# A change to a kernel

A Trainium2 kernel in raw Bass. Each change is traced through the code before it is run; then its result is given, and at the end why.

## The inputs

From the reference program:

~~~python
D_MODEL = 2048
BATCH = 1
SEQ = 128
DEPTH = 1
DEC_BATCH = 1
DEC_SEQ = 512
PAST_LEN = 256
GRID_W = 64
N_HEADS = 16
Q_LORA = 512
KV_LORA = 256
D_NOPE = 128
D_ROPE = 64
D_V = 128
ROPE_FREQS = D_ROPE // 4
ROPE_BASE = 10000.0
Q_BLOCK = 128
GM_WIDTH = 2048
GM_GROUPS = 8
GM_GC = GM_WIDTH // GM_GROUPS
CHUNK = 128
N_EXPERTS = 16
D_FF_EXPERT = D_MODEL // 2
EC_FACTOR = 2
IN_SPLITS = (Q_LORA, KV_LORA, D_ROPE, GM_WIDTH, GM_WIDTH, D_MODEL, D_MODEL)
IN_WIDTH = sum(IN_SPLITS)
EPS = 1e-6
kernel_name = "hybrid_mla_gmlp_ec_diffusion_step"
_drawn_inputs = setup_inputs
def setup_inputs(seed: int = 0) -> dict:
    key = jax.random.key(seed)
    ks = jax.random.split(key, 32)
    f = jnp.float32
    nrm = lambda k, shape, s: jax.random.normal(k, shape, f) * s
    L, D, H = DEPTH, D_MODEL, N_HEADS
    return {
        'x_prompt': nrm(ks[0], (BATCH, SEQ, D), 1.0),
        'x_sample': nrm(ks[1], (DEC_BATCH, DEC_SEQ, D), 1.0),
        'c': nrm(ks[2], (DEC_BATCH, D), 1.0),
        'cache_ckv': nrm(ks[3], (DEC_BATCH, L, PAST_LEN, KV_LORA), 1.0),
        'cache_krope': nrm(ks[4], (DEC_BATCH, L, PAST_LEN, D_ROPE), 1.0),
        'c_ctx': nrm(ks[5], (D,), 1.0),
        'g_attn': 1.0 + nrm(ks[6], (L, D), 0.02),
        'g_ffn': 1.0 + nrm(ks[7], (L, D), 0.02),
        'w_ada': nrm(ks[8], (L, D, 6 * D), 0.5 * D ** -0.5),
        'b_ada': nrm(ks[9], (L, 6 * D), 0.02),
        'w_in': nrm(ks[10], (L, D, IN_WIDTH), D ** -0.5),
        'g_qa': 1.0 + nrm(ks[11], (L, Q_LORA), 0.02),
        'w_qb': nrm(ks[12], (L, Q_LORA, H * (D_NOPE + D_ROPE)), Q_LORA ** -0.5),
        'g_kv': 1.0 + nrm(ks[13], (L, KV_LORA), 0.02),
        'w_uk': nrm(ks[14], (L, KV_LORA, H, D_NOPE), KV_LORA ** -0.5),
        'w_uv': nrm(ks[15], (L, KV_LORA, H, D_V), KV_LORA ** -0.5),
        'w_o_mla': nrm(ks[16], (L, H * D_V, D), (H * D_V) ** -0.5),
        'g_sgu': 1.0 + nrm(ks[17], (L, GM_WIDTH), 0.02),
        'w_s': nrm(ks[18], (L, GM_GROUPS, CHUNK, CHUNK), CHUNK ** -0.5),
        'b_s': 1.0 + nrm(ks[19], (L, GM_GROUPS, CHUNK), 0.02),
        'w_o_gm': nrm(ks[20], (L, GM_WIDTH, D), GM_WIDTH ** -0.5),
        'w_out': nrm(ks[21], (L, D, D), D ** -0.5),
        'w_router': nrm(ks[22], (L, D, N_EXPERTS), D ** -0.5),
        'w_e1': nrm(ks[23], (L, N_EXPERTS, D, D_FF_EXPERT), D ** -0.5),
        'w_e3': nrm(ks[24], (L, N_EXPERTS, D, D_FF_EXPERT), D ** -0.5),
        'w_e2': nrm(ks[25], (L, N_EXPERTS, D_FF_EXPERT, D), D_FF_EXPERT ** -0.5),
        'g_final': 1.0 + nrm(ks[26], (D,), 0.02),
    }
def setup_inputs(seed=0):
    import zlib
    import numpy as np
    out = dict(_drawn_inputs(seed))
    spreads = {}
    factors = {'cache_ckv': 8.0,
     'cache_krope': 8.0,
     'g_attn': 2.893,
     'g_ffn': 8.0,
     'g_qa': 8.0,
     'w_qb': 2.703,
     'g_kv': 2.708,
     'w_uk': 3.105,
     'g_sgu': 8.0,
     'b_s': 8.0,
     'g_final': 2.896}
    for name, (base, spread) in spreads.items():
        noise = np.random.default_rng([zlib.crc32(name.encode()), seed]).standard_normal(out[name].shape)
        drawn = base * np.exp(spread * noise) if base else spread * noise
        out[name] = __import__('jax').numpy.asarray(drawn.astype(out[name].dtype))
    for name, factor in factors.items():
        out[name] = (out[name] * factor).astype(out[name].dtype)
    return out
~~~

## The kernel

This version passes the check below. Parts that the changes do not touch are left out, as marked.

~~~python
from contextlib import ExitStack
import numpy as np
import concourse.bass as bass
from concourse import mybir
ALU = mybir.AluOpType
ACT = mybir.ActivationFunctionType
AX = mybir.AxisListType
F32 = mybir.dt.float32
F32R = mybir.dt.float32r
U32 = mybir.dt.uint32
P = 128
D = 2048
KT = D // P
N_CTX, N_LAT = 128, 512
N_TOK = N_CTX + N_LAT
TT = N_TOK // P
# ... lines 17 to 24 left out
EXPERTS, D_FF = 16, D // 2
CAP_LAT, CAP_CTX = 2 * N_LAT // EXPERTS, 2 * N_CTX // EXPERTS
SLOTS = CAP_LAT + CAP_CTX
NC = 512
KG = 4
PIECE = KG * NC
EPS = 1e-6
# ... lines 32 to 41 left out
        self.hi, self.split, self.used = sem(f"{name}_hi"), sem(f"{name}_split"), sem(f"{name}_used")
        self.n_stage, self.n_w = n_stage, n_w
class Map:
    def __init__(self, nc, at):
        self.nc, self.at = nc, at
    def new(self, name, shape, dtype):
        size = 4 * int(np.prod(shape[1:]))
        t = self.nc.alloc_sbuf_tensor_at(name, list(shape), dtype, offset=self.at)
        self.at += (size + 31) // 32 * 32
        assert self.at <= SBUF_TO, (name, self.at)
        return t
def phase_semaphores(ctx, nc):
    made = []
    def release():
        nc.clear_and_free_semaphores(made)
        nc.all_engine_barrier()
    ctx.callback(release)
    def sem(name):
        made.append(nc.alloc_semaphore(name))
        return made[-1]
    return sem
# ... lines 63 to 75 left out
    return pe.matmul(out, x_lo, w_hi, start=False, stop=last)
def pool_wait(pool, sem, value, passed):
    pool.wait_ge(sem, value)
    pool.sem_inc(passed, 1)
def x_tile(I, t):
    return I["x_prompt"][0] if t == 0 else I["x_sample"][0, bass.ts(t - 1, P), :]
def dense_piece(pe, st, n, g, wslot, W, x_hi, x_lo, acc, acc_ready, acc_free, evacuated, width=NC):
# ... lines 83 to 99 left out
def phase_front(nc, M, I, W, O):
    m = Map(nc, M.phase_at)
    hT_at = m.at
    M.hT_hi = m.new("hT_hi", [P, KT, N_TOK], F32R)
    M.hT_lo = m.new("hT_lo", [P, KT, N_TOK], F32R)
    M.hT_end = m.at
# ... lines 106 to 110 left out
    square = raw.new("x_square", [P, D], F32)
# ... lines 112 to 115 left out
    M.qk_at = m.at
# ... lines 117 to 132 left out
    M.qaT_hi, M.qaT_lo = (m.new(f"qaT_{h}", [P, KG, N_TOK], F32R) for h in ("hi", "lo"))
    m.at = kr_at
    M.krT_hi, M.krT_lo = (m.new(f"krT_{h}", [P, N_KEY], F32R) for h in ("hi", "lo"))
# ... lines 136 to 141 left out
    m.at = kr_at + 2 * 4 * N_KEY
# ... lines 143 to 150 left out
    st = m.new("x_stats", [P, 4, TT], F32)
# ... lines 152 to 165 left out
    with ExitStack() as ctx:
        sem = phase_semaphores(ctx, nc)
        ps = [ctx.enter_context(nc.psum_tensor(f"i_ps{b}", [P, NC], F32)) for b in range(8)]
        ident0, ident_ok, pack_in, c_sil, c_zero, c_ok, one0, one_ok = (
            sem(n) for n in ("ident0", "ident_ok", "pack_in", "c_sil", "c_zero", "c_ok", "one0", "one_ok"))
        x_in = [sem(f"x_in{b}") for b in range(3)]
        x_sq, x_var, x_std, x_inv, x_hat, x_tr, ev_act, ev_dve = (
# ... lines 173 to 185 left out
        q_sq, q_var, q_std, q_inv, q_hat, q_tr, q_hi, q_lo = (sem(f"q_{n}") for n in ("sq", "var", "std", "inv", "hat", "tr", "hi", "lo"))
        k_sq, k_var, k_std, k_inv, k_hat, k_tr, k_hi, k_lo = (sem(f"k_{n}") for n in ("sq", "var", "std", "inv", "hat", "tr", "hi", "lo"))
        rot_part, rot = sem("k_rot_part"), sem("k_rot")
        g_sq, g_sum, g_var, g_std, g_inv, g_hat, g_mm, g_mix, g_tr, g_ev = (
            sem(f"gm_{n}") for n in ("sq", "sum", "var", "std", "inv", "hat", "mm", "mix", "tr", "ev"))
        block = ctx.enter_context(nc.Block())
# ... lines 192 to 201 left out
        def _(sp):
            def load_x(t):
                if t >= 3:
                    sp.wait_ge(x_tr, 4 * (t - 2))
                sp.dma_start(x_row[t % 3][:], x_tile(I, t)).then_inc(x_in[t % 3], 16)
# ... lines 207 to 244 left out
        def _(pool):
# ... lines 246 to 335 left out
        def _(act):
# ... lines 337 to 348 left out
            def rows(g):
# ... lines 350 to 404 left out
            def root(var, std, stats):
                act.wait_ge(var, 1)
                act.activation(stats[:, 2, :], stats[:, 1, :], ACT.Sqrt).then_inc(std, 1)
# ... lines 408 to 441 left out
        def _(dve):
# ... lines 443 to 497 left out
            def squares(done, n, src, dst):
                if n:
                    dve.wait_ge(done, n)
                dve.scalar_tensor_tensor(junk[:, 0:src.shape[-1]], src, 1.0, src, ALU.mult, ALU.mult, accum_out=dst).then_inc(done, 1)
# ... lines 502 to 612 left out
        def _(pe):
# ... lines 614 to 752 left out
def phase_heads(nc, M, I, W):
# ... lines 754 to 777 left out
    with ExitStack() as ctx:
        sem = phase_semaphores(ctx, nc)
        pair = [ctx.enter_context(nc.psum_tensor(f"h_ps{b}", [P, 2, NC], F32)) for b in range(4)]
# ... lines 781 to 788 left out
        block = ctx.enter_context(nc.Block())
# ... lines 790 to 808 left out
        def _(sp):
# ... lines 810 to 830 left out
        def _(pool):
            pool.dma_start(ckvT_hi[:], M.kvT_hi_d[:, 0:2, :]).then_inc(kv_in, 16)
            pool.dma_start(ckvT_lo[:], M.kvT_lo_d[:, 0:2, :]).then_inc(kv_in, 16)
            pool.wait_ge(kv_in, 32)
        @block.scalar
        def _(act):
# ... lines 837 to 908 left out
        def _(dve):
            lo = lambda out, src, hi: dve.tensor_tensor(out, src, hi.bitcast(F32), ALU.subtract)
# ... lines 911 to 919 left out
            def rotate(j):
# ... lines 921 to 925 left out
                dst = rot[j // 2 % 2]
# ... lines 927 to 1005 left out
        def _(pe):
# ... lines 1007 to 1049 left out
            def scores(a, u):
# ... lines 1051 to 1064 left out
                rows = bass.ts(u + 1, P)
# ... lines 1066 to 1116 left out
def phase_projects(nc, M, I, W):
    m = Map(nc, M.phase_at)
    x_hi, x_lo = (m.new(f"xT_{h}", [P, KT, N_TOK], F32R) for h in ("hi", "lo"))
# ... lines 1120 to 1123 left out
    rows = Map(nc, W.lo_at + 8 * PIECE)
# ... lines 1125 to 1129 left out
    M.shift_logit = m.new("shift_logit", [P, 2, EXPERTS], F32)
    M.squares = m.new("x_squares", [P, D // NC, TT], F32)
    M.logitT = m.new("logitT", [EXPERTS, N_TOK], F32)
    res_tmp, junk, xg_T, g_row = (more[:, t, :] for t in range(4))
# ... lines 1134 to 1140 left out
    M.xg = [[wide(first_xg[:, i, t, :]) for t in range(TT)] for i in range(2)]
    M.xg.append([wide(third_xg[:, t, :] if t < 4 else more[:, t, :]) for t in range(TT)])
    M.xg.append([by_j(last_xg, t) for t in range(TT)])
    N_CH = D // NC
    GM, MLA, OUT = range(3)
# ... lines 1146 to 1149 left out
    with ExitStack() as ctx:
        new = phase_semaphores(ctx, nc)
        sem = lambda n: new(f"proj_{n}")
        ps = [ctx.enter_context(nc.psum_tensor(f"p_ps{b}", [P, NC], F32)) for b in range(8)]
        w_in, w_h, w_split, w_used = [sem(f"w_in{b}") for b in range(4)], sem("w_hi"), sem("w_split"), sem("w_used")
        x_in, x_h, x_l = [sem("x_in0"), sem("x_in1")], sem("x_hi"), sem("x_lo")
# ... lines 1156 to 1164 left out
        block = ctx.enter_context(nc.Block())
# ... lines 1166 to 1179 left out
        def _(sp):
# ... lines 1181 to 1184 left out
            def load_x(s, g):
                if x_at(s, g) >= 2:
                    sp.wait_ge(x_l, x_at(s, g) - 1)
                if s == OUT:
                    for b in range(2):
                        sp.wait_ge(turn_out[b], 16 * ((TT * (g + 1) + 1 - b) // 2))
                src = XT[s].rearrange("(g j p) n -> g p j n", g=KG, j=KG)[g]
                sp.dma_start(x_raw[:, g % 2], src).then_inc(x_in[g % 2], 16)
# ... lines 1193 to 1213 left out
        def _(pool):
            tile = lambda ap, t, i, c0=0: ap[bass.ts(t, P), c0 + i * NC:c0 + (i + 1) * NC]
            def load(s, i, t):
                if s == OUT:
                    pool.dma_start(side[:, t, :], x_tile(I, t)[:, bass.ts(i, NC)]).then_inc(side_in[t], 16)
                else:
                    pool.dma_start(side[:, t, :], tile(M.acts, t, i, 3 * D if s == GM else 2 * D)).then_inc(side_in[t], 16)
                    if s == MLA:
                        pool.dma_start(more[:, t, :], tile(M.ma, t, i)).then_inc(side_in[t], 16)
# ... lines 1223 to 1232 left out
            for c in range(3 * N_CH):
                s, i = c // N_CH, c % N_CH
                for t in range(TT):
# ... lines 1236 to 1241 left out
                    elif s != MLA:
                        dst = M.ma if s == GM else M.xn
# ... lines 1244 to 1264 left out
        def _(act):
# ... lines 1266 to 1287 left out
            def square(i, t):
# ... lines 1289 to 1293 left out
                act.activation(junk, side[:, t, :], ACT.Square, accum_out=M.squares[:, i, t:t + 1]).then_inc(sq_ok, 1)
            def xg_turned(i, t):
                n = TT * i + t
                act.wait_ge(xg_tr, n + 1)
                if i < N_CH - 1:
                    if n:
                        act.wait_ge(logit, n)
                    dst, src = wide(xg_T), ps[5]
                else:
                    dst, src = by_j(last_T, t), ps[t]
                act.activation(dst, wide(src[:]), ACT.Copy).then_inc(xg_ev, 1)
            weights(0)
            act.wait_ge(x_in[0], 16)
# ... lines 1307 to 1336 left out
        def _(dve):
            sub = lambda out, src, hi: dve.tensor_tensor(out, src, hi.bitcast(F32), ALU.subtract)
            def weights(n):
                dve.wait_ge(w_h, n + 1)
                sub(W.lo[:, n % 2, :], stage(n), W.hi[:, n % 2, :]).then_inc(w_split, 1)
            def x_part(s, g):
                dve.wait_ge(x_h, x_at(s, g))
                sub(x_lo[:, KG * g:KG * g + KG, :], x_raw[:, g % 2], x_hi[:, KG * g:KG * g + KG, :]).then_inc(x_l, 1)
# ... lines 1345 to 1349 left out
            def gains(i):
                dve.wait_ge(gain_in, 48 * (i + 1))
                for r in range(2):
                    dve.scalar_tensor_tensor(gain[:, r, :], gain[:, r, :], 1.0, g_row, ALU.add, ALU.mult).then_inc(gain_ok, 1)
            def gained(i, t):
# ... lines 1355 to 1361 left out
                dve.tensor_tensor(M.xg[i][t], wide(side[:, t, :]), wide(gain[:, min(t, 1), :]), ALU.mult).then_inc(xg_ok, 1)
            def shift_products():
# ... lines 1364 to 1366 left out
                for r in range(2):
                    dve.tensor_tensor(shift_w[:, :, r, :], w_rp[:], shift_c[:, r, :].rearrange("p (k e) -> p k e", e=1).to_broadcast((P, KT, EXPERTS)),
                                      ALU.mult).then_inc(shift_mul, 1)
# ... lines 1370 to 1379 left out
            def combine(s, i):
# ... lines 1381 to 1383 left out
                for t in range(TT):
                    wait_acc(dve, s, i, t)
                    dve.wait_ge(side_in[t], 16 * (c + 1 if s == GM else 2 * c + 2 - N_CH if s == MLA else c + 1 + N_CH))
                    if s == OUT:
                        if i + t:
                            dve.wait_ge(res, TT * c + t)
                        dve.tensor_tensor(res_tmp, ps[t][:], gate[:, min(t, 1), :], ALU.mult).then_inc(acc_free, 1)
                        dve.wait_ge(acc_free, TT * c + t + 1)
                        dve.tensor_tensor(side[:, t, :], side[:, t, :], res_tmp, ALU.add).then_inc(res, 1)
                        if i == N_CH - 1:
                            gained(i, t)
                    elif s == MLA:
                        dve.tensor_tensor(side[:, t, :], ps[t][:], side[:, t, :], ALU.mult).then_inc(acc_free, 1)
                        dve.wait_ge(acc_free, TT * c + t + 1)
                        dve.tensor_tensor(more[:, t, :], side[:, t, :], more[:, t, :], ALU.add).then_inc(res, 1)
                    else:
                        dve.tensor_tensor(side[:, t, :], ps[t][:], side[:, t, :], ALU.mult).then_inc(acc_free, 1)
# ... lines 1401 to 1403 left out
            for k in range(KG):
                dve.wait_ge(first_h, k + 1)
                sub(x_lo[:, k, :], x_raw[:, 0, k, :], x_hi[:, k, :]).then_inc(first_l, 1)
# ... lines 1407 to 1443 left out
        def _(pe):
# ... lines 1445 to 1518 left out
                        route(i, TT - 1)
                if c == chunk(OUT, 0) and g == 3:
                    sum_shift()
            for t in range(TT):
                turn_xg(N_CH - 1, t)
# ... lines 1524 to 1530 stand in the diff
    X_END = 4 * KT * N_TOK
    m = Map(nc, M.phase_at)
    h_row = [m.new(f"h_row{b}", [P, D], F32) for b in range(3)]
    shift = m.new("shift2_rows", [P, 2, D], F32)
    assert m.at <= M.phase_at + X_END
    m = Map(nc, M.phase_at)
    xg = m.new("xg", [SLOTS, D], F32)
    xT_hi, xT_lo = (m.new(f"xgT_{h}", [P, KT, SLOTS], F32R) for h in ("hi", "lo"))
    sil = m.new("silu_a", [SLOTS, D_FF], F32)
    hid = m.new("hidden", [SLOTS, D_FF], F32)
    HK = D_FF // P
    hT_hi, hT_lo = (m.new(f"hiddenT_{h}", [P, HK, SLOTS], F32R) for h in ("hi", "lo"))
# ... lines 1543 to 1550 left out
    m = Map(nc, M.phase_at + 2 * X_END + X_END // 4 * 3)
    gates = m.new("gates", [SLOTS, EXPERTS], F32)
    rows = m.new("rows", [SLOTS, EXPERTS], U32)
    cur_g = m.new("rows_gather", [SLOTS, 1], U32)
    cur_s = m.new("rows_scatter", [SLOTS, 1], U32)
    cur_gate = m.new("gate_now", [SLOTS, 1], F32)
    st = m.new("r_stats", [P, 4, TT], F32)
    sm = m.new("r_softmax", [P, 4, TT], F32)
    logits = m.new("r_logits", [P, TT, EXPERTS], F32)
    aff = m.new("r_aff", [P, TT, EXPERTS], F32)
    affT = m.new("r_affT", [EXPERTS, N_TOK], F32)
    val = m.new("r_val", [EXPERTS, SLOTS], F32)
# ... lines 1563 to 1570 stand in the diff
        s = Stream(sem, "ew", NS, NW)
        gathered, scattered = M.pool_sem("gathered"), M.pool_sem("scattered")
        idx_g, idx_s, passed, y_free, gate_in = sem("idx_g"), sem("idx_s"), sem("e_passed"), sem("y_free"), sem("gate2_in")
        x_tr, x_hi, x_lo, sil_ok, hid_ok, h_tr, h_hi, h_lo, y_ev = (
            sem(f"e_{n}") for n in ("x_tr", "x_hi", "x_lo", "sil_ok", "hid_ok", "h_tr", "h_hi", "h_lo", "y_ev"))
        sum2, var, std, inv, scaled = (sem(f"r_{n}") for n in ("sum2", "var", "std", "inv", "scaled"))
# ... lines 1577 to 1582 stand in the diff
        @block.sync
        def _(sp):
            def load(n, slot, src):
                load_piece(sp, s, n, slot, stage(slot), src)
            def first(e, n, j0):
                for which in range(2):
                    for q in range(PB):
                        load(n + PB * which + q, (j0 + PB * which + q) % NS, E13[which][e, q])
            def last(e, n, j0):
                for c in range(2):
                    for q in range(PB // 2):
                        load(n + 4 * c + q, (j0 + 4 * c + q) % NS, E2[e, c, q])
            for r in range(2):
                sp.dma_start(shift[:, r, :], M.mod[r:r + 1, 3 * D:4 * D].to_broadcast((P, D))).then_inc(shift_in, 16)
            for q in range(PB):
                load(q, q, E13[0][0, q])
            sp.wait_ge(scaled, 4 * TT)
            for a, b, r in ((0, CAP_LAT, 1), (CAP_LAT, SLOTS, 0)):
# ... lines 1601 to 1610 stand in the diff
            pool.sem_inc(x_tr, 3)
            def gather(e):
                pool_wait(pool, x_tr, 3 * e + 3, passed)
                pool.tensor_copy(cur_g[:], rows[:, bass.ds(e, 1)]).then_inc(idx_g, 1)
                pool_wait(pool, idx_g, e + 1, passed)
                pool.indirect_dma_start(out=xg[:], out_offset=None, in_=M.h2,
                                        in_offset=bass.IndirectOffsetOnAxis(ap=cur_g[:, 0:1], axis=0)).then_inc(gathered, 16)
            def scatter(e):
                pool.tensor_copy(cur_s[:], rows[:, bass.ds(e, 1)]).then_inc(idx_s, 1)
                pool.tensor_copy(cur_gate[:], gates[:, bass.ds(e, 1)]).then_inc(idx_s, 1)
                pool_wait(pool, idx_s, 2 * e + 2, passed)
                pool_wait(pool, y_ev, 2 * e + 3, passed)
                pool.indirect_dma_start(out=M.xn, out_offset=bass.IndirectOffsetOnAxis(ap=cur_s[:, 0:1], axis=0),
                                        in_=y[:], in_offset=None, compute_op=ALU.add).then_inc(scattered, 16)
                pool_wait(pool, scattered, 16 * e + 16, y_free)
            pool.wait_ge(shift_in, 32)
            for t in range(TT):
                pool.wait_ge(scaled, 4 * t + 4)
                pool.tensor_tensor(h_row[t % 3][:], h_row[t % 3][:], shift[:, min(t, 1), :], ALU.add).then_inc(h_ok, 1)
                pool.wait_ge(h_ok, t + 1)
                pool.dma_start(M.h2[bass.ts(t, P), :], h_row[t % 3][:]).then_inc(h_out[t % 3], 16)
            for b in range(3):
                pool.wait_ge(h_out[b], 32 if b < 2 else 16)
            pool.wait_ge(pick_ok, 2)
            gather(0)
            gather(1)
# ... lines 1637 to 1644 stand in the diff
        @block.scalar
        def _(act):
            def hi(n, j, i):
                slot = j % NS
                uses = j // NS + 1 if i is None else N0 // NS + NP // NS * i + j // NS + 1
                w = j % NW if i is None else (N0 + j) % NW
                piece_hi(act, s, n, slot, uses, W.hi[:, w, :], stage(slot))
            def rows_hi(e, g):
                act.wait_ge(x_tr, 3 * e + g + 4)
                dst, src = turned_rows(e, g, True)
                act.activation(dst, src, ACT.Copy).then_inc(x_hi, 1)
            def silu(e):
                act.wait_ge(s.used, NW + PB if isinstance(e, int) and e == 0 else NW + N0 + NP * (e - 1) + PB)
                act.activation(sil[:].rearrange("p (c n) -> p c n", c=2), pair[0][0:SLOTS, :, :], ACT.Silu).then_inc(sil_ok, 1)
            def hidden_hi(e):
                act.wait_ge(h_tr, e + 1)
                act.activation(hT_hi[:].rearrange("p (c k) n -> p c k n", c=2), pair[3][:, :, 0:HK // 2 * SLOTS].rearrange("p c (k n) -> p c k n", n=SLOTS),
                               ACT.Copy).then_inc(h_hi, 1)
            def body(i, rows=True):
                n0 = NP * i + N0
                for j in range(NP):
                    hi(n0 + j + LEAD, j + LEAD, i)
                    if j == 7:
                        silu(i + 1)
                    if j == 8:
                        hidden_hi(i)
                    if j == 16 and rows:
                        rows_hi(i + 2, 0)
                        rows_hi(i + 2, 1)
                    if j == 20 and rows:
                        rows_hi(i + 2, 2)
            def scale_rows(t):
                if t >= 3:
                    act.wait_ge(h_out[t % 3], 16)
                for i in range(4):
                    act.activation(h_row[t % 3][:, bass.ts(i, NC)].rearrange("p (j n) -> p j n", j=KG), M.xg[i][t], ACT.Copy,
                                   scale=st[:, 3, t:t + 1]).then_inc(scaled, 1)
            act.wait_ge(var, 1)
            act.activation(st[:, 2, :], st[:, 1, :], ACT.Sqrt).then_inc(std, 1)
            act.wait_ge(inv, 1)
            scale_rows(0)
            act.wait_ge(neg, 1)
            for t in range(TT):
                act.activation(aff[:, t, :], logits[:, t, :], ACT.Exp, bias=sm[:, 1, t:t + 1],
                               accum_out=sm[:, 2, t:t + 1]).then_inc(ex, 1)
# ... lines 1690 to 1692 left out
            for j in range(LEAD):
                hi(j, j, None)
            for g in range(3):
                rows_hi(0, g)
            for j in range(N0):
                hi(j + LEAD, j + LEAD, None)
                if j == 7:
                    silu(0)
            for g in range(3):
# ... lines 1702 to 1713 stand in the diff
            sub = lambda out, src, part: dve.tensor_tensor(out, src, part.bitcast(F32), ALU.subtract)
            def lo(n, j, i):
                slot = j % NS
                w = j % NW if i is None else (N0 + j) % NW
                piece_lo(dve, s, n, W.lo[:, w, :], stage(slot), W.hi[:, w, :])
            def rows_lo(e, g):
                dve.wait_ge(x_hi, 3 * e + g + 1)
                dst, src = turned_rows(e, g, False)
                sub(dst, src, turned_rows(e, g, True)[0]).then_inc(x_lo, 1)
            def hidden(e):
                dve.wait_ge(s.used, NW + N0 if isinstance(e, int) and e == 0 else NW + N0 + NP * (e - 1) + 2 * PB)
                dve.wait_ge(sil_ok, e + 1)
                dve.tensor_tensor(hid[:].rearrange("p (c n) -> p c n", c=2), pair[1][0:SLOTS, :, :],
                                  sil[:].rearrange("p (c n) -> p c n", c=2), ALU.mult).then_inc(hid_ok, 1)
            def hidden_lo(e):
                dve.wait_ge(h_hi, e + 1)
                sub(hT_lo[:].rearrange("p (c k) n -> p c k n", c=2), pair[3][:, :, 0:HK // 2 * SLOTS].rearrange("p c (k n) -> p c k n", n=SLOTS),
                    hT_hi[:].rearrange("p (c k) n -> p c k n", c=2)).then_inc(h_lo, 1)
            def out(e, c, n_end):
                dve.wait_ge(s.used, NW + n_end)
                if c == 0:
                    dve.wait_ge(y_free, e + 1)
                    dve.wait_ge(idx_s, 2 * e + 2)
                half = lambda t: t[:, bass.ts(c, D // 2)].rearrange("p (c n) -> p c n", c=2)
                dve.scalar_tensor_tensor(half(y), pair[2 + c][0:SLOTS, :, :], cur_gate[:], half(gate2), ALU.mult, ALU.mult).then_inc(y_ev, 1)
            def body(i, rows=True):
                n0 = NP * i + N0
                for j in range(NP):
                    lo(n0 + j + LEAD, j + LEAD, i)
                    if j == 8:
                        hidden_lo(i)
                    if j == 15:
                        hidden(i + 1)
                    if j == 16 and rows:
                        rows_lo(i + 2, 0)
                        rows_lo(i + 2, 1)
                    if j == 19:
                        out(i, 0, n0 + 2 * PB + 4)
                    if j == 20 and rows:
                        rows_lo(i + 2, 2)
                    if j == 23:
                        out(i, 1, n0 + 2 * PB + 8)
            half = lambda i: M.squares[:, 2 * i:2 * i + 2, :]
            dve.tensor_tensor(half(0), half(0), half(1), ALU.add).then_inc(sum2, 1)
            dve.wait_ge(sum2, 1)
            dve.tensor_tensor(st[:, 0, :], M.squares[:, 0, :], M.squares[:, 1, :], ALU.add).then_inc(sum2, 1)
            dve.wait_ge(sum2, 2)
            dve.tensor_scalar(st[:, 1, :], st[:, 0, :], 1.0 / D, EPS, ALU.mult, ALU.add).then_inc(var, 1)
            dve.wait_ge(std, 1)
            dve.reciprocal(st[:, 3, :], st[:, 2, :]).then_inc(inv, 1)
            dve.wait_ge(inv, 1)
            dve.wait_ge(log_tr, 1)
            for t in range(TT):
                dve.scalar_tensor_tensor(logits[:, t, :], pair[1][:, 0, bass.ts(t, EXPERTS)], st[:, 3, t:t + 1], M.shift_logit[:, min(t, 1), :],
                                         ALU.mult, ALU.add).then_inc(log_ok, 1)
# ... lines 1769 to 1771 left out
            dve.tensor_scalar(sm[:, 1, :], sm[:, 0, :], -1.0, None, ALU.mult).then_inc(neg, 1)
            for t in range(TT):
                dve.wait_ge(ex, t + 1)
                dve.reciprocal(sm[:, 3, t:t + 1], sm[:, 2, t:t + 1]).then_inc(ex_inv, 1)
                dve.wait_ge(ex_inv, t + 1)
                dve.tensor_scalar(aff[:, t, :], aff[:, t, :], sm[:, 3, t:t + 1], None, ALU.mult).then_inc(aff_ok, 1)
            dve.wait_ge(aff_tr, TT)
            dve.tensor_copy(affT[:, 0:N_LAT], pair[2][0:EXPERTS, 0, :]).then_inc(aff_ev, 1)
            dve.tensor_copy(affT[:, N_LAT:], pair[2][0:EXPERTS, 1, 0:N_CTX]).then_inc(aff_ev, 1)
# ... lines 1781 to 1789 left out
                dve.match_replace(affT[:, a:b], v8, affT[:, a:b], -1.0).then_inc(picked, 1)
                n += 2
                dve.wait_ge(picked, n)
            dve.tensor_copy(idx_f[:], idx[:]).then_inc(picked, 1)
            dve.wait_ge(picked, n + 1)
            dve.tensor_scalar(idx_f[:, 0:CAP_LAT], idx_f[:, 0:CAP_LAT], float(N_CTX), None, ALU.add).then_inc(picks, 1)
# ... lines 1796 to 1801 stand in the diff
                rows_lo(0, g)
            for j in range(N0):
                lo(j + LEAD, j + LEAD, None)
            hidden(0)
            dve.wait_ge(gate_in, 32)
            for g in range(3):
# ... lines 1808 to 1823 stand in the diff
            pe.sem_inc(y_ev, 1)
            def turn_rows(e, g):
                if g == 0:
                    pe.wait_ge(gathered, 16 * e + 16)
                    if not (isinstance(e, int) and e == 0):
                        pe.wait_ge(sil_ok, e)
                if g == 2:
                    pe.wait_ge(x_lo, 3 * e + 1)
                a, b = TXG[g]
                for k in range(a, b):
                    ins = pe.transpose(pair[0][:, g % 2, bass.ts(k - a, SLOTS)], xg[:, bass.ts(k, P)], M.ident[0:SLOTS, 0:SLOTS])
                ins.then_inc(x_tr, 1)
            def up(n, q, w, out):
                pe.wait_ge(s.split, n + 1 + NS)
                for j in range(2):
                    k = 2 * q + j
                    for c in range(2):
                        cols = slice(j * D_FF + c * NC, j * D_FF + (c + 1) * NC)
                        ins = product(pe, out[0:SLOTS, c, :], xT_hi[:, k, :], xT_lo[:, k, :], W.hi[:, w, cols], W.lo[:, w, cols], k == 0, k == KT - 1)
                ins.then_inc(s.used, 1)
            def turn_hidden(e):
                pe.wait_ge(hid_ok, e + 1)
                pe.wait_ge(y_ev, 2 * e + 1)
                for k in range(HK):
                    ins = pe.transpose(pair[3][:, k // (HK // 2), bass.ts(k % (HK // 2), SLOTS)], hid[:, bass.ts(k, P)], M.ident[0:SLOTS, 0:SLOTS])
                ins.then_inc(h_tr, 1)
            def down(e, n, c, q, w):
                if q == 0 and c == 0:
                    pe.wait_ge(h_lo, e + 1)
                pe.wait_ge(s.split, n + 1 + NS)
                for j in range(2):
                    k = 2 * q + j
                    for cc in range(2):
                        cols = slice(j * D // 2 + cc * NC, j * D // 2 + (cc + 1) * NC)
                        ins = product(pe, pair[2 + c][0:SLOTS, cc, :], hT_hi[:, k, :], hT_lo[:, k, :], W.hi[:, w, cols], W.lo[:, w, cols], k == 0, k == HK - 1)
                ins.then_inc(s.used, 1)
            def body(i, rows=True):
                n0 = NP * i + N0
                pe.wait_ge(x_lo, 3 * i + 6)
                pe.wait_ge(sil_ok, i + 1)
                for q in range(PB):
                    up(n0 + q, q, (N0 + q) % NW, pair[0])
                turn_hidden(i)
                for q in range(PB):
                    up(n0 + PB + q, q, (N0 + PB + q) % NW, pair[1])
                for c in range(2):
                    for q in range(PB // 2):
                        j = 2 * PB + 4 * c + q
                        down(i, n0 + j, c, q, (N0 + j) % NW)
                        if j == 16 and rows:
                            turn_rows(i + 2, 0)
                            turn_rows(i + 2, 1)
                        if j == 20 and rows:
                            turn_rows(i + 2, 2)
            for t in range(TT):
                ins = pe.transpose(pair[1][:, 0, bass.ts(t, EXPERTS)], M.logitT[:, bass.ts(t, P)], M.ident[0:EXPERTS, 0:EXPERTS])
            ins.then_inc(log_tr, 1)
            for t in range(TT):
                pe.wait_ge(aff_ok, t + 1)
                out = pair[2][0:EXPERTS, 0, bass.ts(t - 1, P)] if t else pair[2][0:EXPERTS, 1, 0:P]
# ... lines 1884 to 1890 stand in the diff
            for q in range(PB):
                up(q, q, q % NW, pair[0])
            for q in range(PB):
                up(PB + q, q, (PB + q) % NW, pair[1])
            for g in range(3):
# ... lines 1896 to 1958 stand in the diff
    inv = inv.astype(np.float32)
    return np.stack([(t // 64).astype(np.float32)[:, None] * inv, (t % 64).astype(np.float32)[:, None] * inv], 1)
def constants():
    a = rope_angles()
    cos = np.ones((N_TOK, 2, 2, ROPE_FREQS), np.float32)
    sin = np.zeros((N_TOK, 2, 2, ROPE_FREQS), np.float32)
    cos[N_CTX:] = np.cos(a)[:, :, None, :]
    sin[N_CTX:] = np.stack([-np.sin(a), np.sin(a)], 2)
# ... lines 1967 to 1972 left out
def build(nc, I, O, phases=99):
    outer = ExitStack()
    M, W = Names(), Names()
    M.pool_sem = lambda name: outer.enter_context(nc.semaphore(name))
    keep = Map(nc, SBUF_FROM)
    M.ident = keep.new("ident", [P, P], F32)
    M.c_st = keep.new("c_st", [P, KT, 32], F32)
    W.at = keep.at
    W.stage = keep.new("w_stage", [P, 4, PIECE], F32)
    W.hi_at = keep.at
    W.hi = keep.new("w_hi", [P, 3, PIECE], F32R)
    W.lo_at = keep.at
    W.lo = keep.new("w_lo", [P, 3, PIECE], F32R)
    M.phase_at = keep.at
    dram = lambda name, shape: nc.dram_tensor(name, shape, F32, kind="Internal").ap()
    M.mod = dram("mod", [2, 6 * D])
    M.acts = dram("acts", [N_TOK, 4 * D])
    M.oaT = dram("oaT", [D, N_TOK])
    M.ma = dram("ma", [N_TOK, D])
    M.mT = dram("mT", [D, N_TOK])
    M.xn = dram("xn", [N_TOK, D])
    M.h2 = dram("h2", [N_TOK, D])
    M.obT = dram("obT", [D, N_TOK])
    rounded = lambda name, shape: nc.dram_tensor(name, shape, F32R, kind="Internal").ap()
    M.qaT_hi_d, M.qaT_lo_d = (rounded(f"qaT_{h}_d", [P, KG, N_TOK]) for h in ("hi", "lo"))
    M.kvT_hi_d, M.kvT_lo_d = (rounded(f"kvT_{h}_d", [P, 3, N_KEY]) for h in ("hi", "lo"))
    M.ckvT_d = dram("ckvT_d", [P, 2, N_TOK])
# ... lines 2000 to 2006 stand in the diff
def pieces(w, width):
    return w.reshape(KG, KG, P, -1, width).transpose(3, 0, 2, 1, 4).reshape(-1, KG, P, KG * width)
def laid_out(name, a):
    if name in ("w_o_mla", "w_o_gm", "w_out"):
        return pieces(a[0], NC)
    if name in ("w_e1", "w_e3"):
        return a.reshape(EXPERTS, 8, 2, P, D_FF).transpose(0, 1, 3, 2, 4).reshape(EXPERTS, 8, P, PIECE)
    if name == "w_e2":
        return a.reshape(EXPERTS, 4, 2, P, 2, D // 2).transpose(0, 4, 1, 3, 2, 5).reshape(EXPERTS, 2, 4, P, PIECE)
# ... lines 2016 to 2041 left out
def kernel(**inputs):
# ... lines 2043 to 2045 left out
    arrays, I, O = {}, {}, {}
# ... lines 2047 to 2055 left out
    for name, a in {**rest, **constants(), **front_inputs(**front), **mix_inputs(**mix), **head_weights(**own)}.items():
        a = np.ascontiguousarray(laid_out(name, np.asarray(a)))
        arrays[f"in_{name}"] = a
        I[name] = nc.dram_tensor(f"in_{name}", a.shape, mybir.dt.from_np(a.dtype), kind="ExternalInput").ap()
    for name, shape in _OUTS.items():
        O[name] = nc.dram_tensor(f"out_{name}", shape, F32, kind="ExternalOutput").ap()
# ... lines 2062 to 2064 left out
~~~

## The check

Each version is built for the chip and then run in the instruction-level simulator with its race detector on. The run must end, and the outputs must be finite and agree with the reference within bounds. A version can fail by a data race, a semaphore race, a deadlock, NaN or inf, wrong values, a read of memory that it has not written, or a refusal by the build. The simulator fills memory that was never written with NaN and refuses most reads of bytes that still belong to an earlier tile.

## Change 1, to the kernel above

~~~diff
--- before.py
+++ after.py
@@ -1524,7 +1524,7 @@
                 if t:
                     route(N_CH - 1, t - 1)
             route(N_CH - 1, TT - 1)
-def phase_experts(nc, M, I, W):
+def phase_experts(nc, M, I, W, O):
     PB, NP = 8, 24
     N0 = 2 * PB
     LEAD, NS, NW = 3, 8, 3
@@ -1563,8 +1563,17 @@
     idx = m.new("r_idx", [EXPERTS, SLOTS], U32)
     idx_f = m.new("r_idx_f", [EXPERTS, SLOTS], F32)
     assert m.at <= M.phase_at + 2 * X_END + X_END // 4 * 3 + 4 * 4 * NC
+    rows_lat, rows_ctx = m.new("rows_lat", [CAP_LAT, 1], U32), m.new("rows_ctx", [CAP_CTX, 1], U32)
+    fst, rst = m.new("f_stats", [P, 5, TT], F32), m.new("last_stats", [SLOTS, 5], F32)
+    assert m.at <= M.phase_at + 2 * X_END + X_END // 4 * 3 + 6144
+    g_final = Map(nc, M.phase_at + 2 * X_END + X_END // 4 * 3 + 6144).new("g_final_rows", [P, D], F32)
+    f_x = [[Map(nc, M.phase_at + at).new(f"f_x{b}{h}", [P, D // 2], F32) for h, at in enumerate(ats)] for b, ats in enumerate((
+        (X_END, X_END + 2 * D), (2 * X_END + 4 * D, 2 * X_END + 6 * D), (2 * X_END + 8 * D, X_END + X_END // 4 + 3 * 4 * PIECE)))]
+    N_F = len(f_x)
+    LAST = EXPERTS - 1
     stage = lambda slot: W.stage[:, slot, :] if slot < 4 else more_stage[slot - 4][:]
     TXG = ((0, 6), (6, 12), (12, 16))
+    F_AT = (23, 24, 25, 28, 30)
     with ExitStack() as ctx:
         sem = phase_semaphores(ctx, nc)
         pair = [ctx.enter_context(nc.psum_tensor(f"e_ps{b}", [P, 2, NC], F32)) for b in range(4)]
@@ -1577,6 +1586,10 @@
         log_tr, log_ok, top, neg, ex, ex_inv, aff_ok, aff_tr, aff_ev, picked, picks, pick_tr, pick_ok = (
             sem(f"r_{n}") for n in ("log_tr", "log_ok", "top", "neg", "ex", "ex_inv", "aff_ok", "aff_tr", "aff_ev", "picked", "picks", "pick_tr", "pick_ok"))
         shift_in, h_ok, h_out = sem("r_shift_in"), sem("r_h_ok"), [M.pool_sem(f"r_h_out{b}") for b in range(3)]
+        f_in, f_out, g_in = [M.pool_sem(f"f_in{b}") for b in range(N_F)], [M.pool_sem(f"f_out{b}") for b in range(N_F)], sem("f_g_in")
+        f_sq, f_sum, f_var, f_std, f_inv, f_ok, rows_y_ok, last_out = (
+            *(sem(f"f_{n}") for n in ("sq", "sum", "var", "std", "inv", "ok", "rows")), M.pool_sem("last_out"))
+        l_x, l_sq, l_sum, l_var, l_std, l_inv, l_ok = (sem(f"last_{n}") for n in ("x", "sq", "sum", "var", "std", "inv", "ok"))
         block = ctx.enter_context(nc.Block())
         E13 = [I[n] for n in ("w_e1", "w_e3")]
         E2 = I["w_e2"]
@@ -1601,10 +1614,17 @@
                 sp.dma_start(gate2[a:b, :], M.mod[r:r + 1, 5 * D:6 * D].to_broadcast((b - a, D))).then_inc(gate_in, 16)
             for q in range(PB):
                 load(PB + q, q, E13[1][0, q])
-            with sp.Fori(0, EXPERTS - 1) as i:
+            with sp.Fori(0, EXPERTS - 2) as i:
                 first(i + 1, NP * i + N0, 0)
                 last(i, NP * i + N0 + 2 * PB, 2 * PB)
-            last(EXPERTS - 1, NP * (EXPERTS - 1) + N0, 0)
+            n0 = NP * (LAST - 1) + N0
+            for q in range(PB):
+                load(n0 + q, q, E13[0][LAST, q])
+            sp.dma_start(g_final[:], I["g_final"].rearrange("(a n) -> a n", a=1).to_broadcast((P, D))).then_inc(g_in, 16)
+            last(LAST - 1, n0 + PB, 0)
+            for q in range(PB):
+                load(n0 + 2 * PB + q, q, E13[1][LAST, q])
+            last(LAST, n0 + 3 * PB, 0)
         @block.gpsimd
         def _(pool):
             pool.sem_inc(y_free, 1)
@@ -1637,8 +1657,34 @@
             with pool.Fori(0, EXPERTS - 2) as i:
                 gather(i + 2)
                 scatter(i)
-            scatter(EXPERTS - 2)
-            scatter(EXPERTS - 1)
+            scatter(LAST - 1)
+            def load_x(t):
+                for h in range(2):
+                    pool.dma_start(f_x[t % N_F][h][:], M.xn[bass.ts(t, P), bass.ts(h, D // 2)]).then_inc(f_in[t % N_F], 16)
+            pool.tensor_copy(cur_s[:], rows[:, LAST:LAST + 1]).then_inc(idx_s, 1)
+            pool.tensor_copy(cur_gate[:], gates[:, LAST:LAST + 1]).then_inc(idx_s, 1)
+            pool_wait(pool, idx_s, 2 * LAST + 2, passed)
+            pool_wait(pool, x_tr, 3 * LAST + 6, passed)
+            pool.indirect_dma_start(out=xg[:], out_offset=None, in_=M.xn,
+                                    in_offset=bass.IndirectOffsetOnAxis(ap=cur_s[:, 0:1], axis=0)).then_inc(gathered, 16)
+            for t in range(N_F):
+                load_x(t)
+            for t in range(TT):
+                pool.wait_ge(f_ok, 2 * t + 2)
+                dst = O["y_prompt"][0] if t == 0 else O["y_sample"][0, bass.ts(t - 1, P), :]
+                for h in range(2):
+                    pool.dma_start(dst[:, bass.ts(h, D // 2)], f_x[t % N_F][h][:]).then_inc(f_out[t % N_F], 16)
+                if t + N_F < TT:
+                    pool.wait_ge(f_out[t % N_F], 32)
+                    load_x(t + N_F)
+            for b in range(N_F):
+                pool.wait_ge(f_out[b], 32 * len(range(b, TT, N_F)))
+            pool.wait_ge(rows_y_ok, 2)
+            pool.wait_ge(l_ok, 2)
+            for a, b, which, y_all in ((0, CAP_LAT, rows_lat, O["y_sample"][0]), (CAP_LAT, SLOTS, rows_ctx, O["y_prompt"][0])):
+                pool.indirect_dma_start(out=y_all, out_offset=bass.IndirectOffsetOnAxis(ap=which[:, 0:1], axis=0),
+                                        in_=xg[a:b, :], in_offset=None).then_inc(last_out, 16)
+            pool.wait_ge(last_out, 32)
         def turned_rows(e, g, hi):
             a, b = TXG[g]
             return (xT_hi if hi else xT_lo)[:, a:b, :], pair[0][:, g % 2, 0:(b - a) * SLOTS].rearrange("p (k n) -> p k n", n=SLOTS)
@@ -1702,12 +1748,45 @@
                 rows_hi(1, g)
             with act.Fori(0, EXPERTS - 2) as i:
                 body(i)
-            body(EXPERTS - 2, rows=False)
-            n0 = NP * (EXPERTS - 1) + N0
-            hidden_hi(EXPERTS - 1)
-            for j in range(PB):
-                if j + LEAD < PB:
-                    hi(n0 + j + LEAD, j + LEAD, EXPERTS - 1)
+            def f_squares(t):
+                act.wait_ge(f_in[t % N_F], 32 * (t // N_F + 1))
+                for h in range(2):
+                    if t + h:
+                        act.wait_ge(f_sq, 2 * t + h)
+                    else:
+                        act.wait_ge(sil_ok, EXPERTS)
+                    act.activation(pair[0][:], f_x[t % N_F][h][:].rearrange("p (c n) -> p c n", c=2), ACT.Square,
+                                   accum_out=fst[:, h, t:t + 1]).then_inc(f_sq, 1)
+            def f_root(t):
+                act.wait_ge(f_var, t + 1)
+                act.activation(fst[:, 3, t:t + 1], fst[:, 2, t:t + 1], ACT.Sqrt).then_inc(f_std, 1)
+            def l_square(h):
+                act.wait_ge(l_x, h + 1)
+                if h:
+                    act.wait_ge(l_sq, 1)
+                else:
+                    act.wait_ge(f_sq, 2 * TT)
+                act.activation(pair[0][0:SLOTS], xg[:, bass.ts(h, D // 2)].rearrange("p (c n) -> p c n", c=2), ACT.Square,
+                               accum_out=rst[:, h:h + 1]).then_inc(l_sq, 1)
+            n0 = NP * (LAST - 1) + N0
+            for j in range(4 * PB):
+                if j + LEAD < 4 * PB:
+                    hi(n0 + j + LEAD, j + LEAD, LAST - 1)
+                if j == 5:
+                    hidden_hi(LAST - 1)
+                if j == 7:
+                    silu(LAST)
+                if j == 24:
+                    hidden_hi(LAST)
+                for t, at in enumerate(F_AT):
+                    if j == at:
+                        f_squares(t)
+                    if j == at + 1:
+                        f_root(t)
+            l_square(0)
+            l_square(1)
+            act.wait_ge(l_var, 1)
+            act.activation(rst[:, 3:4], rst[:, 2:3], ACT.Sqrt).then_inc(l_std, 1)
         @block.vector
         def _(dve):
             dve.sem_inc(s.split, NS)
@@ -1796,6 +1875,8 @@
             dve.wait_ge(pick_tr, 1)
             dve.tensor_copy(rows[:], pair[3][0:SLOTS, 0, EXPERTS:2 * EXPERTS]).then_inc(pick_ok, 1)
             dve.tensor_copy(gates[:], pair[3][0:SLOTS, 0, 0:EXPERTS]).then_inc(pick_ok, 1)
+            dve.tensor_scalar(rows_lat[:], pair[3][0:CAP_LAT, 0, 2 * EXPERTS - 1:2 * EXPERTS], -float(N_CTX), None, ALU.add).then_inc(rows_y_ok, 1)
+            dve.tensor_copy(rows_ctx[:], pair[3][0:CAP_CTX, 0, 3 * EXPERTS - 1:3 * EXPERTS]).then_inc(rows_y_ok, 1)
             for j in range(LEAD):
                 lo(j, j, None)
             for g in range(3):
@@ -1808,16 +1889,63 @@
                 rows_lo(1, g)
             with dve.Fori(0, EXPERTS - 2) as i:
                 body(i)
-            body(EXPERTS - 2, rows=False)
-            n0 = NP * (EXPERTS - 1) + N0
-            hidden_lo(EXPERTS - 1)
-            for j in range(PB):
-                if j + LEAD < PB:
-                    lo(n0 + j + LEAD, j + LEAD, EXPERTS - 1)
-                if j == 3:
-                    out(EXPERTS - 1, 0, n0 + 4)
-                if j == 7:
-                    out(EXPERTS - 1, 1, n0 + 8)
+            def f_variance(t):
+                dve.wait_ge(f_sq, 2 * t + 2)
+                dve.tensor_tensor(fst[:, 2, t:t + 1], fst[:, 0, t:t + 1], fst[:, 1, t:t + 1], ALU.add).then_inc(f_sum, 1)
+                dve.wait_ge(f_sum, t + 1)
+                dve.tensor_scalar(fst[:, 2, t:t + 1], fst[:, 2, t:t + 1], 1.0 / D, EPS, ALU.mult, ALU.add).then_inc(f_var, 1)
+            def f_normal(t):
+                dve.wait_ge(f_std, t + 1)
+                dve.reciprocal(fst[:, 4, t:t + 1], fst[:, 3, t:t + 1]).then_inc(f_inv, 1)
+                dve.wait_ge(f_inv, t + 1)
+                dve.wait_ge(g_in, 16)
+                for h in range(2):
+                    x = f_x[t % N_F][h][:]
+                    dve.scalar_tensor_tensor(x, x, fst[:, 4, t:t + 1], g_final[:, bass.ts(h, D // 2)], ALU.mult, ALU.mult).then_inc(f_ok, 1)
+            def l_add(h):
+                dve.wait_ge(gathered, 16 * EXPERTS + 16)
+                dve.wait_ge(y_ev, 2 * LAST + 2 + h)
+                c = bass.ts(h, D // 2)
+                dve.tensor_tensor(xg[:, c], xg[:, c], y[:, c], ALU.add).then_inc(l_x, 1)
+            def last_hidden():
+                dve.wait_ge(s.used, NW + n0 + 3 * PB)
+                dve.wait_ge(sil_ok, EXPERTS)
+                dve.tensor_tensor(hid[:].rearrange("p (c n) -> p c n", c=2), pair[1][0:SLOTS, :, :],
+                                  sil[:].rearrange("p (c n) -> p c n", c=2), ALU.mult).then_inc(hid_ok, 1)
+            n0 = NP * (LAST - 1) + N0
+            for j in range(4 * PB):
+                if j + LEAD < 4 * PB:
+                    lo(n0 + j + LEAD, j + LEAD, LAST - 1)
+                if j == 5:
+                    hidden_lo(LAST - 1)
+                if j == 11:
+                    out(LAST - 1, 0, n0 + PB + 4)
+                if j == 15:
+                    out(LAST - 1, 1, n0 + 2 * PB)
+                if j == 23:
+                    last_hidden()
+                if j == 24:
+                    hidden_lo(LAST)
+                if j == 27:
+                    out(LAST, 0, n0 + 3 * PB + 4)
+                    l_add(0)
+                for t, at in enumerate(F_AT):
+                    if j == at:
+                        f_variance(t)
+                    if j == at + 1:
+                        f_normal(t)
+            out(LAST, 1, n0 + 4 * PB)
+            l_add(1)
+            dve.wait_ge(l_sq, 2)
+            dve.tensor_tensor(rst[:, 2:3], rst[:, 0:1], rst[:, 1:2], ALU.add).then_inc(l_sum, 1)
+            dve.wait_ge(l_sum, 1)
+            dve.tensor_scalar(rst[:, 2:3], rst[:, 2:3], 1.0 / D, EPS, ALU.mult, ALU.add).then_inc(l_var, 1)
+            dve.wait_ge(l_std, 1)
+            dve.reciprocal(rst[:, 4:5], rst[:, 3:4]).then_inc(l_inv, 1)
+            dve.wait_ge(l_inv, 1)
+            for h in range(2):
+                c = bass.ts(h, D // 2)
+                dve.scalar_tensor_tensor(xg[:, c], xg[:, c], rst[:, 4:5], g_final[0:SLOTS, c], ALU.mult, ALU.mult).then_inc(l_ok, 1)
         @block.tensor
         def _(pe):
             pe.sem_inc(s.used, NW)
@@ -1884,7 +2012,8 @@
                 pe.transpose(out, aff[:, t, :], M.ident[:]).then_inc(aff_tr, 1)
             pe.wait_ge(picks, 1)
             pe.transpose(pair[3][0:SLOTS, 0, 0:EXPERTS], val[:], M.ident[0:EXPERTS, 0:EXPERTS])
-            pe.transpose(pair[3][0:SLOTS, 0, EXPERTS:2 * EXPERTS], idx_f[:], M.ident[0:EXPERTS, 0:EXPERTS]).then_inc(pick_tr, 1)
+            pe.transpose(pair[3][0:SLOTS, 0, EXPERTS:2 * EXPERTS], idx_f[:], M.ident[0:EXPERTS, 0:EXPERTS])
+            pe.transpose(pair[3][0:CAP_CTX, 0, 2 * EXPERTS:3 * EXPERTS], idx_f[:, CAP_LAT:SLOTS], M.ident[0:EXPERTS, 0:EXPERTS]).then_inc(pick_tr, 1)
             for g in range(3):
                 turn_rows(0, g)
             pe.wait_ge(x_lo, 3)
@@ -1896,63 +2025,25 @@
                 turn_rows(1, g)
             with pe.Fori(0, EXPERTS - 2) as i:
                 body(i)
-            body(EXPERTS - 2, rows=False)
-            n0 = NP * (EXPERTS - 1) + N0
-            turn_hidden(EXPERTS - 1)
+            n0 = NP * (LAST - 1) + N0
+            pe.wait_ge(x_lo, 3 * LAST + 3)
+            pe.wait_ge(sil_ok, LAST)
+            for q in range(PB):
+                up(n0 + q, q, (N0 + q) % NW, pair[0])
+                if q == 4:
+                    turn_hidden(LAST - 1)
             for c in range(2):
                 for q in range(PB // 2):
-                    down(EXPERTS - 1, n0 + 4 * c + q, c, q, (N0 + 4 * c + q) % NW)
-def phase_final(nc, M, I, W, O):
-    m = Map(nc, M.phase_at)
-    xr = [m.new(f"f_x{b}", [P, D], F32) for b in range(TT)]
-    g_row = m.new("f_g", [P, D], F32)
-    square = m.new("f_square", [P, D], F32)
-    st = m.new("f_stats", [P, 4, TT], F32)
-    with ExitStack() as ctx:
-        sem = phase_semaphores(ctx, nc)
-        x_in, y_out = [sem(f"f_x_in{t}") for t in range(TT)], sem("f_y_out")
-        g_in, sq, var, std, inv, y_ok = (sem(f"f_{n}") for n in ("g_in", "sq", "var", "std", "inv", "y_ok"))
-        block = ctx.enter_context(nc.Block())
-        @block.sync
-        def _(sp):
-            for t in range(TT):
-                sp.dma_start(xr[t][:], M.xn[bass.ts(t, P), :]).then_inc(x_in[t], 16)
-                if t == 0:
-                    sp.dma_start(g_row[:], I["g_final"].rearrange("(a n) -> a n", a=1).to_broadcast((P, D))).then_inc(g_in, 16)
-            for t in range(TT):
-                sp.wait_ge(y_ok, t + 1)
-                dst = O["y_prompt"][0] if t == 0 else O["y_sample"][0, bass.ts(t - 1, P), :]
-                sp.dma_start(dst, xr[t][:]).then_inc(y_out, 16)
-            sp.wait_ge(y_out, 16 * TT)
-        @block.scalar
-        def _(act):
-            def squares(t):
-                act.wait_ge(x_in[t], 16)
-                if t:
-                    act.wait_ge(sq, t)
-                act.activation(square[:], xr[t][:], ACT.Square, accum_out=st[:, 0, t:t + 1]).then_inc(sq, 1)
-            def root(t):
-                act.wait_ge(var, t + 1)
-                act.activation(st[:, 2, t:t + 1], st[:, 1, t:t + 1], ACT.Sqrt).then_inc(std, 1)
-            squares(0)
-            for t in range(TT):
-                root(t)
-                if t + 1 < TT:
-                    squares(t + 1)
-        @block.vector
-        def _(dve):
-            def variance(t):
-                dve.wait_ge(sq, t + 1)
-                dve.tensor_scalar(st[:, 1, t:t + 1], st[:, 0, t:t + 1], 1.0 / D, EPS, ALU.mult, ALU.add).then_inc(var, 1)
-            variance(0)
-            dve.wait_ge(g_in, 16)
-            for t in range(TT):
-                dve.wait_ge(std, t + 1)
-                dve.reciprocal(st[:, 3, t:t + 1], st[:, 2, t:t + 1]).then_inc(inv, 1)
-                dve.wait_ge(inv, t + 1)
-                dve.scalar_tensor_tensor(xr[t][:], xr[t][:], st[:, 3, t:t + 1], g_row[:], ALU.mult, ALU.mult).then_inc(y_ok, 1)
-                if t + 1 < TT:
-                    variance(t + 1)
+                    j = PB + 4 * c + q
+                    down(LAST - 1, n0 + j, c, q, (N0 + j) % NW)
+            for q in range(PB):
+                j = 2 * PB + q
+                up(n0 + j, q, (N0 + j) % NW, pair[1])
+            turn_hidden(LAST)
+            for c in range(2):
+                for q in range(PB // 2):
+                    j = 3 * PB + 4 * c + q
+                    down(LAST, n0 + j, c, q, (N0 + j) % NW)
 def rope_angles():
     t = np.arange(N_LAT)
     inv = 1.0 / (10000.0 ** (np.arange(ROPE_FREQS, dtype=np.float32) / ROPE_FREQS))
@@ -2000,7 +2091,7 @@
     todo = [lambda: phase_front(nc, M, I, W, O),
             lambda: phase_heads(nc, M, I, W),
             lambda: phase_projects(nc, M, I, W),
-            lambda: phase_experts(nc, M, I, W), lambda: phase_final(nc, M, I, W, O)]
+            lambda: phase_experts(nc, M, I, W, O)]
     for phase in todo[:phases]:
         phase()
     outer.close()
~~~

### Trace

1. The hunks in order.
 - `phase_experts` gains `O`.
 - SBUF: `rows_lat`, `rows_ctx`, `fst`, `rst`, `g_final`, three split `f_x` buffers; constants `N_F=3`, `LAST=15`, `F_AT`.
 - Semaphores: `f_in`, `f_out`, `last_out` (pool_sem), and the `f_*` and `l_*` ones.
 - SP: the loop is one trip shorter; the tail loads w1[15], w2[14], w3[15], w2[15], with `g_final` between.
 - Pool: `scatter(15)` gives way to a gather of `M.xn` rows into `xg`, loads and stores of `f_x`, and two indirect writes of outputs.
 - ACT, DVE, PE: `body(14)` and the old tail become 32-piece tails.
 - PE makes one more transpose into `pair[3]`, DVE two more copies out of it.
 - `phase_final` goes.

2. Small tiles, in bytes from the `gates` base: 64+64+32+32+32 = 224; `st`, `sm` 96 each, 416; `logits`, `aff` 320 each, 1056; `affT` 2560, 3616; `val`, `idx`, `idx_f` 320 each, 4576; the new four 32+32+128+32 = 224, so 4800. The limit is 6144. Closed.

3. `g_final` sits at 112640+6144 = 118784 to 126976 past `phase_at`. The prefix of W is 512+2048+32768+24576+24576 = 84480, so the end is `SBUF_FROM`+211456. `SBUF_FROM` and `SBUF_TO` are left out, so no verdict on that total.

4. `f_x` ranges: 40960–49152, 90112–98304, 98304–102400, 75776–79872. The placement of `y`, `gate2`, `more_stage` is in left-out lines, so overlap cannot be decided. Loading starts after expert 14's scatter completes.

5. Output indices. `idx_f[:, 64:80]` is [16,16], transposed into columns 32..47, partitions 0..15; column 47 is expert 15. `rows_lat` reads column 31 and subtracts 128, undoing the `float(N_CTX)` addition. Does PE overwrite `pair[3]` before these reads? Its next write is `turn_hidden(0)`, behind `hid_ok`, incremented by a later DVE instruction; the Trainium skill gives VectorE as strict FIFO. Ordered.

6. Pool counts. `scatter(14)` waits `y_ev` 31 = 1+2·15, then `scattered` 240. New copies bring `idx_s` to 32 = 2·15+2. `x_tr` 3·15+6 = 51 = 3+48, so all transposes out of `xg` are done. The extra gather makes `gathered` 272 = 16·16+16, which `l_add` waits for. `y_free` reaches 1+15 = 16, which `out(15,0)` needs. `f_out[0]` ends at 64 (t=0,3), `f_out[2]` at 32. Counts agree.

7. SP pieces. Fourteen trips cover up to piece 351; n0 = 24·14+16 = 352. The tail runs n0..n0+7 for w1[15], +8..+15 for w2[14], +16..+23 for w3[15], +24..+31 for w2[15]; slots are j%8. `hi` with i=14 computes uses 2+42+j//8+1 = 45+j//8, and 352/8 = 44 earlier uses. The W slot is (16+j)%3, and 352%3 = 16%3 = 1. PE uses the same formula. Consistent.

8. The reuse rule for W slots. `W.hi` has 3 slots and piece n takes the slot of piece n-3. `piece_hi` is left out, but `pe.sem_inc(s.used, NW)` preloads 3, and PE adds one per consumed piece; writing piece n safely requires the `up` or `down` of piece n-3 to have finished. The old tail agrees: it ran `hidden_hi(EXPERTS - 1)` before `hi(n0 + 3)`, when the `down` pieces started at that n0.

9. First part of the tail. ACT at j=5 issues `hi(n0+8)`, which needs piece n0+5 consumed. PE reaches it after `turn_hidden(14)`, which waits `hid_ok` 15 (given in body 13) and `y_ev` 29 = 1+2·14. Both are available, so `hi(n0+8)` passes, then `hidden_hi(14)` sees `h_tr` 15. DVE does `lo(n0+8)`, then `hidden_lo(14)`. `down` of n0+8 waits `h_lo` 15 and starts. ACT at j=8, `hi(n0+11)`, needs n0+8 consumed: available, since `hidden_hi(14)` came three trips before. Closed.

10. Middle part. ACT j=7: `silu(15)` needs n0+8 pieces consumed, and PE has done eight `up`s. DVE j=11: `out(14,0,n0+12)`; j=15: `out(14,1,n0+16)`; each preceding `lo` needs a piece no later than the one `out` waits for. `pair[1]` is free for w3 since `hid_ok` 15 was waited. Closed.

11. Last part, trip by trip. At j=23 ACT issues `hi(n0+26)`, needing n0+23, the last `up`: available. `f_squares(0)` needs `sil_ok` 16 and `f_in[0]` 32; `scatter(14)` depends only on `out(14,1)` at DVE j=15, so it passes. DVE at j=23 does `lo(n0+26)`, `last_hidden()` (needs n0+24 pieces consumed), then `f_variance(0)`. PE runs `turn_hidden(15)`: `hid_ok` 16, `y_ev` 31 both met; `h_tr` becomes 16.

12. j=24. Does ACT reach `hidden_hi(LAST)`? The order in the trip is `hi(n0 + j + LEAD, ...)` first, so `hi(n0+27)`, and only then `if j == 24: hidden_hi(LAST)`. Piece n0+27 goes to slot (16+27)%3 = 1; n0+24 holds slot (16+24)%3 = 1. So `hi(n0+27)` needs piece n0+24 consumed. That piece is the first `down(LAST, ...)`, with q=0, c=0, which begins with `pe.wait_ge(h_lo, e + 1)`, i.e. 16.

13. `h_lo` 16 comes only from `hidden_lo(LAST)`, which waits `h_hi` 16. `h_hi` 16 comes only from ACT's `hidden_hi(LAST)`, which stands behind the blocked `hi(n0+27)`. DVE is blocked likewise: `lo(n0+27)` stands before `hidden_lo(LAST)` and needs that same hi part. No other instruction increments `h_hi` or `h_lo`. The cycle is ACT `hi(n0+27)` → PE `down` of n0+24 → DVE `hidden_lo(15)` → ACT `hidden_hi(15)` → behind `hi(n0+27)`. It closes on every schedule.

14. Could the wait in `piece_hi` be looser? Without it the slot would be overwritten before PE reads it, which the passing version's three-slot pipeline could not survive. The existing positions also match: `hidden(i + 1)` at j=15 follows `lo(n0+18)`, needing n0+15, exactly the last piece that its own wait names. The rule of n-3 therefore stands.

15. Remaining places. The final stage writes `pair[0]` with ACT only, after `sil_ok` 16, and PE no longer writes that pair. `l_square(0)` waits `f_sq` 10, `l_square(1)` `l_sq` 1. The later `l_add` and output stores are never reached.

16. Weighing: the unseen space total and buffer placement are open but show no fault in printed lines. The cycle at j=24 of the tail is certain on every schedule, because `hidden_hi(LAST)` is queued one trip too late for a three-slot W buffer. The forecast is a deadlock among ACT, DVE and PE in the last expert.

Verdict before the run: it deadlocks (chance of passing: 4 in 100).

### Result

The version deadlocked.

~~~text
DeadlockException: Deadlock detected!
simulate(): machine quiescent with 12 timeline(s) still parked — deadlock:
  Core 0: DVE waits for ACT, ACT waits for PE, PE waits for DVE.
  The program has branches, so an instruction said to be still to come may never run.
  Core 0: DVE is stuck at I-18005 (TensorTensor, kernel.py:72): ew_hi (Sem108) is 379 and must be >= 380. ACT I-17593 (Activation, kernel.py:69) would add 1, but ACT is stuck at it; 4 more instructions would add to it.
  Core 0: ACT is stuck at I-17593 (Activation, kernel.py:69): ew_used (Sem110) is 379 and must be >= 380. PE I-19121 (Matmult, kernel.py:76) would add 1, but comes 12 instructions after I-19109, where PE is stuck; 7 more instructions would add to it.
  Core 0: PE is stuck at I-19109 (EventSemaphore, just before kernel.py:74): e_h_lo (Sem140) is 15 
~~~

## Trying a fix

Steps 12 and 13 found it: piece 352+27 = 379 makes ACT and DVE wait for `ew_used` and `ew_hi` 380, both at 379, while PE holds at `e_h_lo` 15. Both `hidden_hi(LAST)` and `hidden_lo(LAST)` must precede their trip-24 weight waits.

~~~diff
--- before.py
+++ after.py
@@ -1777,5 +1777,5 @@
                 if j == 7:
                     silu(LAST)
-                if j == 24:
+                if j == 23:
                     hidden_hi(LAST)
                 for t, at in enumerate(F_AT):
@@ -1925,5 +1925,5 @@
                 if j == 23:
                     last_hidden()
-                if j == 24:
+                if j == 23:
                     hidden_lo(LAST)
                 if j == 27:
~~~

At trip 23, ACT converts piece n0+26 and DVE runs `last_hidden`; PE transposes, then both hidden parts complete before piece n0+27 is requested. `hidden_lo(LAST)` also precedes `f_variance(0)`, so no new wait cycle appears. All semaphore totals and space stay unchanged. The main remaining risk is an overlap of `f_x` or `g_final` with buffers whose placement is left out, which the deadlock could have hidden. Chance of passing: 86 in 100.

The patched version passed the check.

The pass confirms that the tail now ends without a race and with right values; the patched version was not run on a chip. The patch cures the fault and keeps the whole change. `f_squares(0)` and `f_variance(0)` now queue behind the hidden conversions. "Both hidden parts complete before piece n0+27 is requested" is too strong: ACT can reach that wait before DVE finishes `hidden_lo(LAST)`. Neither move was tested alone.

## Why change 1 failed

The deciding rule comes from the code and the message: three W slots, and a consumed-piece wait at their reuse. Whatever the consumer of piece n-3 waits for must stand ahead of the conversion of piece n. Before the change, `hidden_hi(EXPERTS - 1)` and `hidden_lo(EXPERTS - 1)` stood ahead of the tail's first lookahead.

A chip would hang as well (not run): the Trainium skill gives ScalarE and VectorE strict FIFO queues and MATMULs in program order, so the waits stay circular.

The trace in hindsight. The forecast before the first run was right, and steps 12 and 13 decided it. Step 8 inferred the wait inside the left-out `piece_hi` from slot reuse and the old tail, and the message bears it out. Steps 3 and 4 left the space total and buffer placement open; the patched version passes with neither altered, so the check found no fault there. No second fault showed.

To carry over. When a tail of a software pipeline is reordered, take each lookahead write of a slot (here the hi and lo conversions) and find the consumer whose completion frees that slot. Where an instruction that this consumer needs, directly or through other waits, shares a queue with such a write, it must be queued ahead of it.
